# A change to a kernel

A Trainium2 kernel in raw Bass. Each change is traced through the code before it is run; then its result is given, and at the end why.

## The inputs

From the reference program:

~~~python
D_MODEL = 1024
BATCH = 1
SEQ = 512
DEPTH = 1
DEC_BATCH = 8
DEC_SEQ = 4
PAST_LEN = 2048
PAGE_SIZE = 128
HEAD_DIM = 64
NSA_HEADS = 8
NSA_KV_HEADS = 2
NSA_REP = NSA_HEADS // NSA_KV_HEADS
CMP_STRIDE = 16
CMP_BLOCK = 2 * CMP_STRIDE
CMP_HIDDEN = 2 * HEAD_DIM
SEL_BLOCK = 64
SEL_TOPN = 16
NSA_WINDOW = 512
NSA_QBLOCK = 64
DIL_HEADS = 4
DIL_CONFIGS = ((128, 1), (512, 4), (2048, 16))
N_DIL = 3
DIL_QBLOCK = 128
ROPE_THETA = 500000.0
ROPE_DIM = HEAD_DIM // 4
N_GROUPS = 4
EXPERTS_PER_GROUP = 8
N_EXPERTS = N_GROUPS * EXPERTS_PER_GROUP
EXPERT_TOPK = 2
EXPERT_FF = 256
MOE_BLOCK = 128
RMS_EPS = 1e-6
NSA_Q_DIM = NSA_HEADS * HEAD_DIM
NSA_KV_DIM = NSA_KV_HEADS * HEAD_DIM
DIL_DIM = DIL_HEADS * HEAD_DIM
SPLIT_POINTS = (NSA_Q_DIM,
                NSA_Q_DIM + 6 * NSA_KV_DIM,
                NSA_Q_DIM + 6 * NSA_KV_DIM + 3 * NSA_HEADS,
                NSA_Q_DIM + 6 * NSA_KV_DIM + 3 * NSA_HEADS + 3 * N_DIL * DIL_DIM)
~~~

The reference program's inputs, by name, type and shape:

~~~text
x_prompt: float32 [1, 512, 1024]
x_sample: float32 [8, 4, 1024]
cache_nsa_paged: float32 [1, 160, 128, 4, 2, 64]
cache_nsa_win: float32 [1, 8, 512, 2, 2, 64]
cache_dil_w128: float32 [1, 8, 128, 2, 4, 64]
cache_dil_w512: float32 [1, 8, 512, 2, 4, 64]
cache_dil_w2048: float32 [1, 8, 2048, 2, 4, 64]
page_table: int32 [8, 16]
norm_mix: float32 [1, 1024]
w_in: float32 [1, 1024, 5656]
cmp_pe_k: float32 [1, 32, 64]
cmp_w1_k: float32 [1, 2048, 128]
cmp_w2_k: float32 [1, 128, 64]
cmp_pe_v: float32 [1, 32, 64]
cmp_w1_v: float32 [1, 2048, 128]
cmp_w2_v: float32 [1, 128, 64]
w_branch_nsa: float32 [1, 512, 1024]
w_branch_dil: float32 [1, 256, 1024]
w_out: float32 [1, 1024, 1024]
norm_ffn: float32 [1, 1024]
router_grp_w: float32 [1, 1024, 4]
router_grp_b: float32 [1, 4]
router_exp_w: float32 [1, 1024, 32]
router_exp_b: float32 [1, 32]
expert_w_up: float32 [1, 32, 1024, 512]
expert_w_down: float32 [1, 32, 256, 1024]
norm_final: float32 [1024]
~~~

## The kernel

This version passes the check below. Parts that the changes do not touch are left out, as marked.

~~~python
import concourse.bass as bass
from concourse import mybir
from contextlib import ExitStack
import numpy as np
F32, I32, BF16 = mybir.dt.float32, mybir.dt.int32, mybir.dt.bfloat16
ALU, ACT, AX = mybir.AluOpType, mybir.ActivationFunctionType, mybir.AxisListType
P = 128
D = 1024
KD = D // P
TP, BS, SS = 512, 8, 4
TS = BS * SS
T = TP + TS
NT = TP // P
ROWS = [P] * NT + [TS]
# ... lines 15 to 36 left out
MAXOVER = (2 * T - 1) // BLK
# ... lines 38 to 62 left out
MERGE_RING = 3
class Link:
    def __init__(self, eng, sem, base=None):
        self.eng, self.sem, self.base, self.n = eng, sem, base, 0
    def __call__(self, ins):
        self.n += 1
        ins.then_inc(self.sem, 1)
        if self.base is None:
# ... lines 71 to 86 left out
class Program:
# ... lines 88 to 97 left out
    def ps(self, ctx, name, shape):
        return ctx.enter_context(self.nc.psum_tensor(name, shape, F32))
# ... lines 100 to 107 left out
            def _(sp):
                sp.nop()
# ... lines 110 to 112 left out
    def credit(self):
        with self.nc.Block() as block:
            @block.sync
            def _(sp):
                for s in self.uncredited:
# ... lines 118 to 129 stand in the diff
            s_ev = self.sem(f"{tag}_hT_written")
            s_rms = self.sem(f"{tag}_rms_ready")
            s_dve = self.sem(f"{tag}_dve_chain")
            s_st = self.sem(f"{tag}_h_stored")
            with nc.Block() as block:
                @block.sync
                def _(sp):
                    if on_sync is not None:
                        on_sync(sp)
                    if h_store is not None:
                        for t in range(NT + 1):
                            sp.wait_ge(s_h, t + 1)
                            sp.dma_start(h_store[t * P:t * P + ROWS[t], :], h[:ROWS[t], t, :]).then_inc(s_st, 16)
                        sp.wait_ge(s_st, 16 * (NT + 1))
                @block.scalar
                def _(act):
                    for t in range(NT + 1):
                        if s_x is not None:
# ... lines 148 to 153 left out
                        act.activation(ms[:ROWS[t], t:t + 1], ms[:ROWS[t], t:t + 1], ACT.Sqrt,
                                       bias=self.eps[:ROWS[t], :], scale=1.0 / D).then_inc(s_rms, 1)
                    if split is not None:
                        for t in range(NT + 1):
                            for half in range(2):
                                act.wait_ge(s_tp, 2 * t + half + 1)
                                act.copy(split[1](t)[:, 4 * half:4 * half + 4, :],
                                         tp[:, 2 * (t % 2) + half, :, :ROWS[t]]).then_inc(s_ev, 1)
                @block.gpsimd
                def _(pool):
                    if on_pool is not None:
                        on_pool(pool)
                def evacuate(dve, link, t):
                    n = ROWS[t]
                    if split is not None:
                        rest, whole = split
# ... lines 170 to 175 left out
                        dve.wait_ge(s_tp, 2 * t + half + 1)
                        dve.tensor_copy(hT[:, 4 * half:4 * half + 4, t * P:t * P + n],
                                        tp[:, 2 * (t % 2) + half, :, :n]).then_inc(s_ev, 1)
# ... lines 179 to 186 stand in the diff
                        dve.wait_ge(s_rms, t + 1)
                        inv = ms[:n, NT + 1 + t:NT + 2 + t]
                        link(dve.reciprocal(inv, ms[:n, t:t + 1]))
                        dve.scalar_tensor_tensor(h[:n, t, :], xt[:n, t, :], inv, gain[:n, :],
                                                 ALU.mult, ALU.mult).then_inc(s_h, 1)
# ... lines 192 to 203 stand in the diff
                        if t >= 2:
                            pe.wait_ge(s_ev, 2 * t - 2)
                        for k in range(KD):
                            ins = pe.transpose(tp[:, 2 * (t % 2) + k // 4, k % 4, :n],
                                               h[:n, t, k * P:(k + 1) * P], self.ident[:n, :n])
                            if k % 4 == 3:
                                ins.then_inc(s_tp, 1)
    def project(self, hT, hT_rest, w, wu, wr, s_w, rows, src, tables_loaded):
# ... lines 212 to 215 left out
        with ExitStack() as s:
# ... lines 217 to 223 left out
            self.s_mw = [self.sem(f"merge_w_loaded{j}") for j in range(MERGE_RING)]
            self.credit()
            with nc.Block() as block:
                @block.sync
                def _(sp):
# ... lines 229 to 236 left out
                    for m in range(MERGE_RING):
# ... lines 238 to 275 left out
                def _(act):
                    with act.Fori(0, TURNS) as i:
                        for u in range(2):
                            copies(act, 0, act.copy, s_act, u, i)
                    copies(act, 0, act.copy, s_act, 0, TURNS)
                @block.vector
                def _(dve):
                    def split(u, k):
                        dve.wait_ge(s_w[u], 16 * k + 16 + CREDIT)
                        upper_part(dve, wu[:, u], w[:, u]).then_inc(s_up, 1)
                        dve.wait_ge(s_up, 2 * k + u + 1 + CREDIT)
                        rest_part(dve, wr[:, u], w[:, u], wu[:, u]).then_inc(s_sp, 1)
                    split(0, 0)
                    with dve.Fori(0, TURNS) as i:
                        split(1, i)
                        copies(dve, 1, dve.tensor_copy, s_dve, 0, i)
                        split(0, i + 1)
                        copies(dve, 1, dve.tensor_copy, s_dve, 1, i)
                    copies(dve, 1, dve.tensor_copy, s_dve, 0, TURNS)
    def load_merge_w(self, sp, m):
        c = C_MRG + m * P
        sp.dma_start(self.merge_w[:, m % MERGE_RING], self.i["w_in"][0][:, c:c + P].rearrange("(k p) c -> p k c", p=P)
                     ).then_inc(self.s_mw[m % MERGE_RING], 16)
    def finish_rows(self, rows, qrot, src, kcT, vc, hT, hT_rest, sg):
# ... lines 300 to 302 left out
        with ExitStack() as s:
# ... lines 304 to 306 left out
            kp = self.ps(s, "pc_kp", [P, 512])
            b = self.compress_buffers(s, "pc", n, tp, hp, kp, self.lsem("pc_transposed"),
# ... lines 309 to 314 left out
            s_mu = self.sem("merge_w_upper_ready")
            s_ms = self.sem("merge_w_split")
            s_mm = self.sem("merge_half_summed")
# ... lines 318 to 323 stand in the diff
                def _(sp):
                    def next_merge_w(ms):
                        for m in ms:
                            sp.wait_ge(s_mm, 2 * (m - MERGE_RING) + 2)
# ... lines 328 to 359 left out
                def _(pe):
                    def merge_gate(m):
                        pe.wait_ge(s_ms, m + 1)
                        q = m % MERGE_RING
                        for half in range(2):
# ... lines 365 to 367 left out
                            tok = slice(half * HT, (half + 1) * HT)
                            for c in range(KD):
                                ins = product_of_parts(pe, mg[n % 3][:, 0:HT],
# ... lines 371 to 377 stand in the diff
                        merge_gate(m)
                @block.scalar
                def _(act):
# ... lines 381 to 389 left out
                    for t in range(NT + 1):
                        act.copy(qrot[:ROWS[t], t, :], rows[:ROWS[t], t, 0:QD]).then_inc(s_qc, 1)
                    for t in range(NT + 1):
# ... lines 393 to 398 stand in the diff
                    for j in range(2):
                        act.wait_ge(s_mst[j], 16 * KD)
                def rotate(eng, which, n, t, r):
# ... lines 402 to 420 left out
                def _(dve):
                    def split_merge_w(m):
                        q = m % MERGE_RING
                        dve.wait_ge(self.s_mw[q], 16 * (m // MERGE_RING) + 16)
                        if m >= MERGE_RING:
                            dve.wait_ge(s_mm, 2 * (m - MERGE_RING) + 2)
                        upper_part(dve, self.merge_w_upper[:, q], self.merge_w[:, q]).then_inc(s_mu, 1)
                        dve.wait_ge(s_mu, m + 1)
                        rest_part(dve, self.merge_w_rest[:, q], self.merge_w[:, q], self.merge_w_upper[:, q]).then_inc(s_ms, 1)
# ... lines 430 to 432 left out
                    def between_copies(kg):
                        if kg == 0:
                            rotate_dil(0)
                        else:
                            split_merge_w(kg + 2)
# ... lines 438 to 445 stand in the diff
                        rotate_dil(t)
                        split_merge_w(2 * t + 4)
                        split_merge_w(2 * t + 5)
                    for m in range(14, 2 * KD):
                        split_merge_w(m)
                @block.gpsimd
                def _(pool):
                    for t in range(NT + 1):
                        m = ROWS[t]
                        rotate(pool, 0, 2 * t, t, rows[:m, t, C_KS:C_KS + 4 * KVD].rearrange(
                            "p (a x h d) -> p a x h d", a=2, x=2, d=HD)[:, :, 0])
                        pool.wait_ge(s_qc, t + 1 + CREDIT)
                        pool.nop(nofuse=True)
                        rotate(pool, 0, 2 * t + 1, t, qrot[:m, t, :].rearrange("p (a h d) -> p a h d", a=1, d=HD))
# ... lines 460 to 468 left out
    def first_loads(self, rows, gain, w):
# ... lines 470 to 473 left out
        s_id, s_gain, s_eps = self.sem("identity_loaded"), self.sem("gain_loaded"), self.sem("eps_and_zeros_ready")
        s_cmp, s_m, s_c = self.sem("cmp_w_loaded"), self.sem("masks_loaded"), self.sem("tables_loaded")
        s_cast = self.sem("masks_cast")
        self.s_pages = self.sem("page_table_loaded")
        self.credit()
# ... lines 479 to 492 stand in the diff
                dve.memset(self.w2k[:, :, :], 0.0).then_inc(s_eps, 1)
        def load_tables(sp):
# ... lines 495 to 499 left out
                sp.dma_start(self.page_rows[c:P:8, 0, :], self.i["page_table"].rearrange("b p -> p b"),
                             allow_slow_non_contiguous=True).then_inc(self.s_pages, 16)
# ... lines 502 to 515 stand in the diff
                    ins = pe.matmul(bp[:, 64 + kv:65 + kv], self.w1[:, kv, j, :], self.peT[:, kv, j:j + 1],
                                    start=j == 0, stop=j == 15)
            ins.then_inc(s_bp, 1)
        def pe_copied(dve, bp):
            dve.wait_ge(s_bp, 1)
            dve.tensor_copy(self.peT[:, :, :], bp[:, 0:32].rearrange("p (a j) -> p a j", a=2)).then_inc(s_bd, 1)
        def bias_copied(dve, bp):
# ... lines 523 to 532 stand in the diff
        return self.ks[:parts, a:a + n]
    def r(self, name):
        a, n = R_AT[name]
# ... lines 536 to 539 left out
    def compress_buffers(self, s, tag, n, tp, hp, kp, s_tp, s_ev, tp_per=8, ev_per=4):
        b = dict(n=n, tp=tp, hp=hp, kp=kp, s_tp=s_tp, s_ev=s_ev, tp_per=tp_per, ev_per=ev_per)
# ... lines 542 to 548 left out
    def compress_pe(self, pe, b, src, call, src_ready, beside=None):
        n = b["n"]
        e0 = b["ev_per"] * call + b["ev_per"] - 4
        def transposes(kg):
            src_ready(kg)
            for half in range(2):
                pe.wait_ge(b["s_ev"][half], e0 + kg + CREDIT)
                for jj in range(4):
                    ins = pe.transpose(b["tp"][half][:, jj * n:(jj + 1) * n], src(kg, 4 * half + jj),
                                       self.ident[:n, :n])
                ins.then_inc(b["s_tp"], 1)
        def hidden(kg):
# ... lines 561 to 563 left out
            for j in range(16):
                ins = pe.matmul(b["hp"][kg % 2][:, 0:n - 1], self.w1[:, kg // 2, j, :],
# ... lines 566 to 568 left out
        for kg in range(4):
            if kg < 3:
                transposes(kg + 1)
            if beside is not None:
                beside(kg)
            hidden(kg)
        if beside is not None:
            beside(4)
        pe.wait_ge(b["s_g"], 4 * call + 4 + CREDIT)
        pe.wait_ge(b["s_out"], 2 * call + CREDIT)
        for g in range(2):
            pe.matmul(b["kp"][:, 0:n - 1], self.w2k[:, g, :], b["hid"][:, g, 0:n - 1], start=g == 0, stop=g == 1)
        for g in range(2):
            ins = pe.matmul(b["kp"][0:n - 1, P + g * HD:P + (g + 1) * HD], b["hid"][:, 2 + g, 0:n - 1],
# ... lines 583 to 593 left out
    def compress_act(self, act, b, call, beside=None):
# ... lines 595 to 602 left out
        for kg in range(4):
            if kg < 3:
                self.compress_copies(act, act.copy, b, 1, kg + 1, call)
            if beside is not None:
                beside(kg)
            gelu(kg)
    def compress_dve(self, dve, b, call, kT, v, beside=None):
        n = b["n"]
        for kg in range(4):
            self.compress_copies(dve, dve.tensor_copy, b, 0, kg, call)
            if beside is not None:
                beside(kg)
        dve.wait_ge(b["s_kv"], call + 1 + CREDIT)
        dve.tensor_copy(kT, b["kp"][:, 0:n - 1]).then_inc(b["s_out"], 1)
        dve.tensor_copy(v, b["kp"][0:n - 1, P:2 * P]).then_inc(b["s_out"], 1)
    def prompt_nsa(self, rows, qrot, kcT, vc, o_tok):
# ... lines 619 to 621 left out
        with ExitStack() as s:
# ... lines 623 to 664 left out
            with nc.Block() as block:
                @block.tensor
                def _(pe):
                    for j, c in enumerate((C_KS, C_KW)):
                        for t in range(NT):
                            ins = pe.transpose(PT[j][:, t * P:(t + 1) * P], rows[:, t, c:c + KVD], self.ident[:, :])
# ... lines 671 to 674 left out
                    with pe.Fori(0, REP) as r:
# ... lines 676 to 678 left out
                        for j in range(2):
                            for t in range(NT):
                                ins = pe.transpose(PT[j][:, t * P:(t + 1) * P], stq[:, j, t, :], self.ident[:, :])
# ... lines 682 to 700 left out
                        def trans(u):
                            g, i = divmod(u, NT)
                            pe.wait_ge(s_ex, U * r + u + 1 + CREDIT)
                            for j, copied in enumerate((s_pd, s_pa)):
                                pe.wait_ge(copied, U * r + u + CREDIT)
                                for kb in range(i + 1):
                                    ins = pe.transpose(PT[j][:, kb * P:(kb + 1) * P],
                                                       ex[:, u % 2, j, kb * P:(kb + 1) * P], self.ident[:, :])
                                ins.then_inc(s_t, 1)
                        def pv(u):
# ... lines 711 to 714 left out
                            for j, (c, copied) in enumerate(((C_VS, s_pd), (C_VW, s_pa))):
# ... lines 716 to 729 left out
                        for g in range(KVH):
                            ins = pe.transpose(CT[:, g, :],
                                               cx[:, g * NT:(g + 1) * NT, :].rearrange("p u c -> p (u c)"), self.ident[:, :])
# ... lines 733 to 740 left out
                def _(sp):
                    sp.dma_start(self.ks[:, :], self.c["sample"]).then_inc(s_ks, 16)
                    sp.wait_ge(s_z, 1 + CREDIT)
                    for i in range(NT):
                        sp.dma_start(vcz[32 * i:32 * i + NC, i, :], vc[:, :]).then_inc(s_vz, 16)
                    with sp.Fori(0, REP) as r:
                        sp.wait_ge(s_qt, 2 * r + 2 + CREDIT)
                        for j in range(BS // REP):
                            self.move_cache(sp, "cache_dil_w2048", "dil2048_sample", BS // REP * r + j)
                    sp.wait_ge(s_ks, 16 + CREDIT)
                @block.gpsimd
                def _(pool):
                    pool.memset(vcz[:, :, :], 0.0).then_inc(s_z, 1)
                    pool.memset(cx[:, :, :], 0.0).then_inc(s_z, 1)
                    pool.memset(qT[:, :, :, :], 0.0).then_inc(s_z, 1)
                    with pool.Fori(0, REP) as r:
                        pool.wait_ge(s_qt, 2 * r + CREDIT)
                        pool.nop(nofuse=True)
                        for j, src in ((1, qrot), (0, rows)):
                            q = src[:, 0:NT, 0:QD].rearrange("p t (g x) -> p t g x", g=KVH)[:, :, :, bass.ds(r * HD, HD)]
                            pool.tensor_copy(stq[:, j].rearrange("p t (g d) -> p t g d", g=KVH), q).then_inc(s_st, 1)
# ... lines 762 to 855 left out
    def prompt_dilated(self, rows, o_tok):
# ... lines 857 to 859 left out
        with ExitStack() as s:
# ... lines 861 to 887 left out
            with nc.Block() as block:
                @block.sync
                def _(sp):
                    with sp.Fori(0, 2) as jp:
                        sp.wait_ge(s_qt, 6 * jp + 6 + CREDIT)
                        for j in range(BS // 2):
                            for src, dst in (("cache_dil_w512", "dil512_sample"), ("cache_dil_w128", "dil128_sample"),
                                             ("cache_nsa_win", "nsa_win_sample")):
                                self.move_cache(sp, src, dst, BS // 2 * jp + j)
                    sp.wait_ge(self.s_rows_out, 16 * self.n_rows_out)
                @block.gpsimd
                def _(pool):
                    pool.memset(qT[:, :, :, :], 0.0).then_inc(s_z, 1)
                    with pool.Fori(0, 2) as jp:
                        pool.wait_ge(s_qt, 6 * jp + CREDIT)
                        pool.nop(nofuse=True)
                        for g in range(3):
                            for qk in range(2):
                                c = col_q(g) + qk * DD
                                pool.tensor_copy(stq[:, qk, g], rows[:, 0:NT, bass.ds(c + jp * P, P)]).then_inc(s_st, 1)
                @block.tensor
                def _(pe):
                    pe.wait_ge(s_z, 1 + CREDIT)
                    with pe.Fori(0, 2) as jp:
                        pe.wait_ge(s_pc[0], 2 * U * jp + CREDIT)
                        pe.wait_ge(s_pc[1], U * jp + CREDIT)
                        for m in range(6):
# ... lines 915 to 918 left out
                            for t in range(NT):
                                ins = pe.transpose(PT[:, m % 2, t * P:(t + 1) * P], stq[:, qk, g, t, :], self.ident[:, :])
# ... lines 921 to 936 left out
                        def trans(u):
                            hh, i = divmod(u, NT)
                            pe.wait_ge(s_ex, U * jp + u + 1 + CREDIT)
                            for g in (1, 2, 0):
# ... lines 941 to 947 left out
                                for a in range(len(blocks(i, g))):
                                    ins = pe.transpose(out[:, a * P:(a + 1) * P], ex[:, u % 2, g, a * P:(a + 1) * P],
                                                       self.ident[:, :])
                                ins.then_inc(s_t, 1)
                        def pv(u):
# ... lines 953 to 956 left out
                            for g in (1, 2, 0):
                                kb = blocks(i, g)
                                c = col_q(g) + 2 * DD
                                for a, b in enumerate(kb):
# ... lines 961 to 1045 left out
    def prompt_outputs_transposed(self, o_tok, oT):
# ... lines 1047 to 1049 left out
        with ExitStack() as s:
# ... lines 1051 to 1053 left out
            with nc.Block() as block:
                @block.tensor
                def _(pe):
                    for c in range(C):
                        if c >= 2:
                            pe.wait_ge(s_ev, c - 1)
                        for t in range(NT):
                            ins = pe.transpose(tp[:, c % 2, t * P:(t + 1) * P], o_tok[:, t, c * P:(c + 1) * P], self.ident[:, :])
                        ins.then_inc(s_tp, 1)
                @block.vector
                def _(dve):
                    dve.wait_ge(self.s_pages, 8 * 16)
                    dve.tensor_scalar(ix[:, 1, :], ix[:, 0, :], float(PAGE // STRIDE), self.k("chunk_in_page"),
                                      ALU.mult, ALU.add).then_inc(s_ix, 1)
                    for c in range(C):
                        dve.wait_ge(s_tp, c + 1)
                        dve.tensor_copy(oT[:, c, 0:TP], tp[:, c % 2, :]).then_inc(s_ev, 1)
    def sample_queries(self, rows, qrot):
# ... lines 1072 to 1074 left out
        with ExitStack() as s:
# ... lines 1076 to 1087 left out
            jobs = [(tl, j, kind, src) for tl in range(2) for j, (kind, src) in enumerate(srcs)]
            turned = [n for n, job in enumerate(jobs) if job[2] != "gate"]
            def turns_before(n):
                return sum(m < n for m in turned)
            with nc.Block() as block:
                @block.tensor
                def _(pe):
                    cols = [C_KS, C_KW] + [col_q(g) + DD + ch * P for g in range(3) for ch in range(2)]
                    for j, c in enumerate(cols):
                        ins = pe.transpose(nk[:, j, :], rows[:TS, t, c:c + P], self.ident[:TS, :TS])
                    ins.then_inc(s_nk, 1)
                    for n in range(len(jobs) + 2):
# ... lines 1100 to 1105 left out
                        if n - 2 in turned:
# ... lines 1107 to 1111 left out
                            for ch in range(1 if kind == "nsa" else 2):
                                ins = pe.transpose(tr[before % 2][:, ch * P:(ch + 1) * P],
                                                   (red[:, m % 4, :] if kind == "nsa" else row[:, m % 4, ch * P:(ch + 1) * P]),
                                                   self.ident[:, :])
                            ins.then_inc(s_tr, 1)
                @block.scalar
                def _(act):
                    for m in turned:
                        tl, j, kind, _ = jobs[m]
                        before = turns_before(m)
                        act.wait_ge(s_tr, before + 1)
                        if kind == "nsa":
                            act.copy(self.qT_nsa[:, tl, j, :], tr[before % 2][:, 0:P]).then_inc(s_cp, 1)
                        else:
                            act.copy(self.qT_dil[:, tl, 2 * (j - 2):2 * (j - 2) + 2, :],
                                     tr[before % 2][:, 0:2 * P].rearrange("p (a r) -> p a r", a=2)).then_inc(s_cp, 1)
# ... lines 1128 to 1155 left out
                def _(pool):
                    pool.tensor_copy(self.vnew[:, 0:KVD], rows[:TS, t, C_VS:C_VS + KVD]).then_inc(s_vn, 1)
                    pool.tensor_copy(self.vnew[:, KVD:2 * KVD], rows[:TS, t, C_VW:C_VW + KVD]).then_inc(s_vn, 1)
                    for g in range(3):
                        c = col_q(g) + 2 * DD
                        pool.tensor_copy(self.vnew[:, 2 * KVD + g * DD:2 * KVD + (g + 1) * DD],
                                         rows[:TS, t, c:c + DD]).then_inc(s_vn, 1)
    def sample_dilated(self, oT):
# ... lines 1164 to 1167 left out
        with ExitStack() as s:
# ... lines 1169 to 1215 left out
            with nc.Block() as block:
                @block.sync
                def _(sp):
                    with sp.Fori(0, 2) as i:
                        for b in range(4):
                            n = i * 4 + b
                            sp.wait_ge(s_pv[b], i + CREDIT)
                            sp.nop(nofuse=True)
                            sp.dma_start(kv12[:, b, 0], caches[1][bass.ds(n, 1)].rearrange("o (c j) x -> c (o j) x", j=4)).then_inc(s_l1[b], 16)
                            sp.dma_start(kv12[:, b, 1], caches[2][bass.ds(n, 1)].rearrange("o (c j) x -> c (o j) x", j=16)[:, 0:SS, :]).then_inc(s_ld[b], 16)
                            sp.dma_start(kvw[:, b], win[bass.ds(n, 1)].rearrange("o (c j) x -> c (o j) x", j=4)).then_inc(s_ld[b], 16)
                            sp.dma_start(kv0[:, b], caches[0][bass.ds(n, 1)].rearrange("o c x -> c (o x)")).then_inc(s_ld[b], 16)
                @block.tensor
                def _(pe):
                    with pe.Fori(0, 2) as i:
# ... lines 1231 to 1279 left out
                        pe.transpose(tq[0:TS, 3 * P:4 * P], ew[:, 512:544], self.ident[:, :]).then_inc(s_tp2, 1)
# ... lines 1281 to 1314 left out
                def _(act):
                    with act.Fori(0, 2) as i:
                        copies(act, act.copy, 1, i)
                        act.wait_ge(s_nm, i + 1 + CREDIT)
                        act.activation(e[:, :], e[:, :], ACT.Exp, bias=st[:, 2:3], scale=SCALE, accum_out=st[:, 4:5])
                        act.activation(ew[:, :], ew[:, :], ACT.Exp, bias=st[:, 3:4], scale=SCALE,
                                       accum_out=st[:, 5:6]).then_inc(s_ex, 1)
                        act.wait_ge(s_tp2, 3 * i + 2 + CREDIT)
                        act.copy(pTw[:, :], tp[1][:, :]).then_inc(s_pt, 1)
                        act.wait_ge(s_tp2, 3 * i + 3 + CREDIT)
                        act.copy(pTn[:, :, :], tq[0:TS, :].rearrange("p (a r) -> p a r", a=4)).then_inc(s_pt, 1)
# ... lines 1326 to 1368 left out
    def sample_nsa(self, oT):
# ... lines 1370 to 1375 left out
        with ExitStack() as s:
# ... lines 1377 to 1396 left out
            kp = self.ps(s, "sn_kp", [P, 512])
# ... lines 1398 to 1427 left out
            with nc.Block() as block:
# ... lines 1429 to 1457 left out
                def _(pe):
                    with pe.Fori(0, 2) as i:
# ... lines 1460 to 1489 left out
                        for q in (4, 0, 1, 2, 3):
# ... lines 1491 to 1494 left out
                            if q == 4:
                                pe.transpose(tp[0][0:N1, 0:P], C[:, :], self.ident[:, :]).then_inc(s_t, 1)
# ... lines 1497 to 1502 left out
                        pe.transpose(mc[0:TS, 0:P], S[:, PAST:KEYS], self.ident[:, :]).then_inc(s_t, 1)
# ... lines 1504 to 1589 left out
                        link(dve.tensor_tensor(big[:, 1, :], big[:, 1, :], k("before"), ALU.mult))
# ... lines 1591 to 1635 left out
    def mix(self, oT, x2, gain, places, wu, wd):
# ... lines 1637 to 1640 left out
        with ExitStack() as s:
# ... lines 1642 to 1654 left out
            s_gain = self.sem("ffn_gain_loaded")
# ... lines 1656 to 1660 left out
            with nc.Block() as block:
                @block.sync
                def _(sp):
# ... lines 1664 to 1675 left out
                    sp.dma_start(gain[:, :], self.i["norm_ffn"][0].partition_broadcast(P)).then_inc(s_gain, 16)
# ... lines 1677 to 1679 left out
                    sp.dma_start(bias[:, 0:NG], self.i["router_grp_b"][0].partition_broadcast(P)).then_inc(self.s_router, 16)
                    sp.dma_start(bias[:, NG:NG + NE], self.i["router_exp_b"][0].partition_broadcast(P)).then_inc(self.s_router, 16)
# ... lines 1682 to 1689 left out
                def _(pe):
                    for m in range(KD):
                        if m % HK == 0:
                            pe.wait_ge(s_w[m // HK], 32)
                        for p, (c0, n) in enumerate(products):
# ... lines 1695 to 1715 left out
                def _(pool):
                    pool.memset(self.no_token[:, :], NOBODY).then_inc(s_z, 1)
# ... lines 1718 to 1738 left out
            return s_gain
    def route(self, h2T, wt, dest, blk, turns):
# ... lines 1741 to 1744 left out
        with ExitStack() as s:
# ... lines 1746 to 1761 left out
            sq = sb("before", [P, NE, NE])
# ... lines 1763 to 1783 left out
            with nc.Block() as block:
                @block.tensor
                def _(pe):
                    pe.wait_ge(self.s_router, 80)
                    for t in range(NTT):
                        for k in range(KD):
                            ins = pe.matmul(ps[:, t, :], h2T[:, k, t * P:(t + 1) * P], wr[:, k, :], start=k == 0, stop=k == KD - 1)
                    ins.then_inc(s_l, 1)
                    pe.wait_ge(s_oh, 1)
                    for t in range(NTT + 1):
                        for u in range(min(t, NTT)):
                            ins = pe.matmul(pp[:, t, :], r("ones"), both[:, u, :], start=u == 0, stop=t == NTT and u == NTT - 1)
                        if t < NTT:
                            ins = pe.matmul(pp[:, t, :], r("earlier"), both[:, t, :], start=t == 0, stop=True)
                    ins.then_inc(s_pp, 1)
                @block.scalar
                def _(act):
                    act.wait_ge(s_sub, 1)
                    act.activation(gx[:, :, :], gx[:, :, :], ACT.Exp).then_inc(s_e, 1)
                    act.wait_ge(s_sub, 2)
                    act.activation(sc[:, 5, :], sc[:, 5, :], ACT.Exp).then_inc(s_e, 1)
                @block.vector
                def _(dve):
# ... lines 1807 to 1844 left out
                    for j in range(2, -(-T // BLK)):
# ... lines 1846 to 1868 left out
                def _(pool):
                    pool.wait_ge(s_ds, 2)
                    pool.wait_ge(self.s_zs, 16)
                    for t in range(NT + 1):
                        for j in range(2):
                            pool.indirect_dma_start(self.tok_d, bass.IndirectOffsetOnAxis(ap=dest[:ROWS[t], j, t:t + 1], axis=0),
                                                    self.token_ids[:ROWS[t], t, j, :], None).then_inc(self.s_sc, 16)
    def experts(self, wu, wd, blk, turns):
# ... lines 1877 to 1879 left out
        with ExitStack() as s:
            ix = self.sb(s, "ex_tokens", [P, 2, 2], I32)
            iy = self.sb(s, "ex_places", [P, 2, 2], I32)
            hg = self.sb(s, "ex_h", [P, 2, D])
# ... lines 1884 to 1887 left out
            ys = self.sb(s, "ex_y", [P, 2, D])
# ... lines 1889 to 1909 left out
            with nc.Block() as block:
# ... lines 1911 to 1935 left out
                def _(pool):
                    def gather(q, k):
# ... lines 1938 to 1942 left out
                        pool.indirect_dma_start(hg[:, q, :], None, self.h2_d,
                                                bass.IndirectOffsetOnAxis(ap=ix[:, q, 0:1], axis=0),
                                                bounds_check=T - 1, oob_is_err=False).then_inc(s_hg[q], 16)
                    def scatter(q, k):
# ... lines 1947 to 1955 left out
                        pool.indirect_dma_start(self.y_d, bass.IndirectOffsetOnAxis(ap=iy[:, q, 1:2], axis=0), ys[:, q, :], None,
                                                bounds_check=2 * T - 1, oob_is_err=False).then_inc(s_y[q], 16)
# ... lines 1958 to 1976 left out
                def _(pe):
                    def turn_h(q, k):
                        pe.wait_ge(s_hg[q], 16 * k + 16)
                        for half in range(2):
                            pe.wait_ge((s_hd, s_ha)[half], 2 * k + q + CREDIT)
                            pe.nop(nofuse=True)
                            for c in range(4 * half, 4 * half + 4):
                                ins = pe.transpose(tp[:, half, (c % 4) * P:(c % 4 + 1) * P], hg[:, q, c:D:KD], self.ident[:, :])
                            ins.then_inc((s_t0, s_th[q])[half], 1)
                    def up_proj(q, k):
# ... lines 1987 to 1989 left out
                        for c in range(KD):
                            for u, r in enumerate(sides):
                                ins = pe.matmul(up_ps[r, q, :], hT[:, q, c, r], wu[:, q, u, c, :], start=c == 0, stop=c == KD - 1)
                        ins.then_inc(s_up[q], 1)
                    def turn_act(q, k):
# ... lines 1995 to 1997 left out
                        for c in range(2):
                            ins = pe.transpose(tq[:, c * P:(c + 1) * P], ac[:, q, c:FF:2], self.ident[:, :])
                        ins.then_inc(s_ta, 1)
                    def down_proj(q, k):
# ... lines 2002 to 2005 left out
                        for half in range(2):
                            for c in range(2):
                                for u, r in enumerate(sides):
# ... lines 2009 to 2057 left out
                def _(dve):
# ... lines 2059 to 2064 left out
                    def copy_y(q, k):
                        dve.wait_ge(s_dn[q], k + 1 + CREDIT)
                        dve.wait_ge(s_y[q], 16 * k + 16)
                        dve.tensor_copy(ys[:, q, 512:D], dn_ps[:, 1, :]).then_inc(s_yd, 1)
# ... lines 2069 to 2081 left out
    def finish(self, x2, wt):
# ... lines 2083 to 2085 left out
        with ExitStack() as s:
            yg = self.sb(s, "fi_y", [P, NT + 1, 2, D])
            gain = self.sb(s, "fi_gain", [P, D])
            sq = self.sb(s, "fi_sq", [P, D])
# ... lines 2090 to 2094 left out
            with nc.Block() as block:
                @block.vector
                def _(dve):
                    link = Link(dve, s_d)
                    def norm(t):
# ... lines 2100 to 2102 left out
                        dve.scalar_tensor_tensor(x2[:n, t, :], x2[:n, t, :], ms[:n, 1, t:t + 1], gain[:n, :],
# ... lines 2104 to 2119 left out
                def _(act):
                    for t in range(NT + 1):
                        n = ROWS[t]
                        act.wait_ge(s_x, t + 1)
                        act.activation(sq[:n, :], x2[:n, t, :], ACT.Square, accum_out=ms[:n, 0, t:t + 1]).then_inc(s_sq, 1)
                        act.wait_ge(s_sq, t + 1)
                        act.activation(ms[:n, 0, t:t + 1], ms[:n, 0, t:t + 1], ACT.Sqrt, bias=self.eps[:n, :],
                                       scale=1.0 / D).then_inc(s_r, 1)
                @block.sync
                def _(sp):
                    for t in range(NT + 1):
                        sp.dma_start(yg[:ROWS[t], t, :, :], self.y_d[2 * t * P:2 * (t * P + ROWS[t]), :].rearrange("(r j) f -> r j f", j=2)
                                     ).then_inc(s_y[t], 16)
                    sp.dma_start(gain[:, :], self.i["norm_final"].partition_broadcast(P)).then_inc(s_g, 16)
                    for t in range(NT + 1):
                        sp.wait_ge(s_o, t + 1)
                        sp.dma_start(y_out[t], x2[:ROWS[t], t, :]).then_inc(s_st, 16)
                    sp.wait_ge(s_st, 16 * (NT + 1))
                    sp.wait_ge(self.s_moved, 16 * self.n_moved)
def shape_constants():
# ... lines 2140 to 2159 left out
    return {"route": route_constants(), "sample": sample_constants(), "cos_sin": cs, "masks": masks, "ident": np.eye(P, dtype=np.float32)}
# ... lines 2161 to 2197 left out
def route_constants():
# ... lines 2199 to 2205 left out
    put("is_token", r + P * np.arange(NT + 1)[None] < T)
# ... lines 2207 to 2216 left out
def decoder_layer(nc, ins, consts, outs):
    with ExitStack() as ctx:
        p = Program(nc, ins, consts, outs, ctx)
        p.merge_d = nc.dram_tensor("merge_gates_scratch", (2 * KD, P, T), F32).ap()
        p.h2_d = nc.dram_tensor("h2_scratch", (T, D), F32).ap()
        p.y_d = nc.dram_tensor("y_scratch", (2 * T, D), F32).ap()
# ... lines 2223 to 2227 left out
        p.ident = p.sb(ctx, "ident", [P, P])
        p.eps = p.sb(ctx, "eps", [P, 1])
        p.merge_w_rest = p.parts_place("merge_w_rest", [P, MERGE_RING, KD, P])
        p.merge_w = p.place_at("merge_w", [P, MERGE_RING, KD, P])
        oT = p.sb(ctx, "oT", [P, (QD + DD) // P, T])
        sample = ctx.enter_context(ExitStack())
        hT_rest = p.parts_place("hT_rest", [P, KD, T])
# ... lines 2235 to 2247 left out
        p.w1 = p.sb(sample, "cmp_w1", [P, 2, 16, P])
# ... lines 2249 to 2253 left out
        p.qT_dil = p.sb(dilated, "qT_dil", [P, 2, 6, P])
# ... lines 2255 to 2258 left out
        rows = p.sb(rows_life, "rows", [P, NT + 1, C_MRG])
# ... lines 2260 to 2263 left out
        p.merge_w_upper = p.parts_place("merge_w_upper", [P, MERGE_RING, KD, P], skip=4 * QR)
# ... lines 2265 to 2268 left out
        vc = p.sb(rows_life, "prompt_vc", [NCH_P - 1, KVD])
        with ExitStack() as source:
            pc_src = p.sb(source, "prompt_cmp_source", [NCH_P, 4, STRIDE, HD])
# ... lines 2272 to 2278 stand in the diff
                split = (hT_rest, lambda t: rows[:, t, 0:KD * ROWS[t]].rearrange("p (k r) -> p k r", k=KD))
                p.norm_transpose("mix", rows[:, :, 0:D], rows[:, :, D:2 * D], rows[:, 2, 2 * D:3 * D], gain,
                                 s_x, s_gain, hT, split=split, **beside)
                p.project(hT, hT_rest, w, w_upper, w_rest, s_w, rows, pc_src, tables_loaded)
            staged = p.qT_dil[:, :, :, :].rearrange("p t a r -> p (t a r)")[:, 0:2 * T].rearrange("p (j t) -> p j t", j=2)
# ... lines 2284 to 2295 left out
        x2 = p.sb(ctx, "x2", [P, NT + 1, D])
# ... lines 2297 to 2303 left out
        wd = p.sb(ctx, "ex_w_down", [P, 2, 2, 2, D])
        with ExitStack() as s:
# ... lines 2306 to 2309 left out
            gain = p.sb(s, "gain_ffn", [P, D])
            s_gain = p.mix(oT, x2, gain, mixing, wu, wd)
            h2T = p.sb(s, "h2T", [P, KD, (NT + 1) * P])
            h2 = p.sb(s, "h2", [P, NT + 1, D])
            squares = p.sb(s, "ffn_squares", [P, D])
            p.norm_transpose("ffn", x2, h2, squares, gain, None, s_gain, h2T, h_store=p.h2_d,
                             on_pool=lambda pool: pool.memset(h2T[:, :, T:(NT + 1) * P], 0.0))
# ... lines 2317 to 2319 left out
OUTS = [
    ("y_prompt", (1, TP, D)), ("y_sample", (BS, SS, D)),
# ... lines 2322 to 2327 left out
INS = ["x_prompt", "x_sample", "cache_nsa_paged", "cache_nsa_win", "cache_dil_w128", "cache_dil_w512",
       "cache_dil_w2048", "page_table", "norm_mix", "w_in", "cmp_pe_k", "cmp_w1_k", "cmp_w2_k", "cmp_pe_v",
# ... lines 2330 to 2349 left out
~~~

## The check

Each version is built for the chip and then run in the instruction-level simulator with its race detector on. The run must end, and the outputs must be finite and agree with the reference within bounds. A version can fail by a data race, a semaphore race, a deadlock, NaN or inf, wrong values, a read of memory that it has not written, or a refusal by the build. The simulator fills memory that was never written with NaN and refuses most reads of bytes that still belong to an earlier tile. The race detector takes semaphore waits and drains, with what follows from them, as order. Queue order serves between TensorE's matmuls and transposes, except in the row-tile case below; on another engine it does not order a compute instruction's write after an earlier compute instruction's read, whatever the distance. It also counts as data races, when nothing orders them, two engines on one PSUM bank and 32-partition quadrant, reads included; two matmuls from different row tiles of one tiling mode into one bank and quadrant; and two Pool instructions in which different Q7 cores both read or both write the same 16 partitions, the cores being counted from each operand's start partition. A wait on an engine's compute instruction covers its earlier compute instructions. Most reads of SBUF or PSUM bytes last written under another tensor's name are refused, padding included.

## Change 1, to the kernel above

~~~diff
--- before.py
+++ after.py
@@ -118,12 +118,11 @@
                     sp.sem_inc(s, CREDIT)
         self.uncredited = []
     def norm_transpose(self, tag, xt, h, sq, gain, s_x, s_gain, hT, h_store=None, on_sync=None, on_pool=None,
-                       beside_pe=None, beside_dve=None, split=None):
+                       s_ident=None, split=None):
         nc = self.nc
         with ExitStack() as s:
             ms = self.sb(s, f"{tag}_ms", [P, 2 * (NT + 1)])
             tp = self.ps(s, f"{tag}_tp", [P, 4, 4, P])
-            bp = self.ps(s, f"{tag}_beside_ps", [P, 512]) if beside_pe else None
             s_sq = self.sem(f"{tag}_squares_summed")
             s_h = self.sem(f"{tag}_h_ready")
             s_tp = self.sem(f"{tag}_transposed")
@@ -179,8 +178,6 @@
                 @block.vector
                 def _(dve):
                     link = Link(dve, s_dve)
-                    if beside_dve is not None:
-                        beside_dve[0](dve, bp)
                     dve.wait_ge(s_gain, 16)
                     for t in range(NT + 1):
                         n = ROWS[t]
@@ -192,12 +189,8 @@
                         if t > 0:
                             evacuate(dve, link, t - 1)
                     evacuate(dve, link, NT)
-                    if beside_dve is not None:
-                        beside_dve[1](dve, bp)
                 @block.tensor
                 def _(pe):
-                    if beside_pe is not None:
-                        beside_pe(pe, bp)
                     for t in range(NT + 1):
                         n = ROWS[t]
                         pe.wait_ge(s_h, t + 1)
@@ -318,6 +311,7 @@
             s_sg = self.sem("merge_gate_half_ready")
             s_mst = [self.sem(f"merge_gates_stored{j}") for j in range(2)]
             HT = T // 2
+            pe_rows_turned, pe_copied, bias_pe, bias_copied, bias_ready = self.bias_steps
             self.credit()
             with nc.Block() as block:
                 @block.sync
@@ -371,7 +365,9 @@
                                                        (self.merge_w_upper[:, q, c, :], self.merge_w_rest[:, q, c, :]),
                                                        (hT[:, c, tok], hT_rest[:, c, tok]), c == 0, c == KD - 1)
                             ins.then_inc(s_mm, 1)
+                    pe_rows_turned(pe, kp)
                     merge_gate(0)
+                    bias_pe(pe, kp)
                     self.compress_pe(pe, b, lambda kg, j: src[:, kg, 2 * j:2 * j + 2, :].rearrange("c a d -> c (a d)"), 0,
                                      lambda kg: None, lambda kg: merge_gate(kg + 1))
                     for m in range(6, 2 * KD):
@@ -393,6 +389,7 @@
                         g = rows[:ROWS[t], t, C_GATE:C_DIL]
                         act.activation(g, g, ACT.Sigmoid).then_inc(s_gt, 1)
                     merge_sigmoid(0)
+                    bias_ready(act)
                     self.compress_act(act, b, 0, lambda kg: merge_sigmoid(kg + 1))
                     for m in range(5, 2 * KD):
                         merge_sigmoid(m)
@@ -438,8 +435,11 @@
                         if kg == 3:
                             rotate_dil(1)
                             split_merge_w(6)
-                    for m in range(MERGE_RING):
-                        split_merge_w(m)
+                    split_merge_w(0)
+                    pe_copied(dve, kp)
+                    split_merge_w(1)
+                    split_merge_w(2)
+                    bias_copied(dve, kp)
                     self.compress_dve(dve, b, 0, kcT, vc, between_copies)
                     split_merge_w(7)
                     for t in range(2, NT + 1):
@@ -479,14 +479,12 @@
         with nc.Block() as block:
             @block.sync
             def _(sp):
-                sp.dma_start(self.ident[:, :], self.c["ident"]).then_inc(s_id, 16)
-                for kv, name in enumerate("kv"):
-                    sp.dma_start(self.pe_rows[:, kv, :], self.i[f"cmp_pe_{name}"][0].rearrange("(j a) d -> j (a d)", a=2)).then_inc(s_cmp, 16)
-                    sp.dma_start(self.w1[:, kv], self.i[f"cmp_w1_{name}"][0].rearrange("(j p) h -> p j h", p=P)).then_inc(s_cmp, 16)
                 for t in range(NT + 1):
                     sp.dma_start(rows[:ROWS[t], t, 0:D], self.x_src[t]).then_inc(s_x[t], 16)
-                sp.dma_start(gain, self.i["norm_mix"][0].partition_broadcast(P)).then_inc(s_gain, 16)
-                sp.wait_ge(s_id, 16)
+            @block.scalar
+            def _(act):
+                act.dma_start(gain, self.i["norm_mix"][0].partition_broadcast(P)).then_inc(s_gain, 16)
+                act.dma_start(self.ident[:, :], self.c["ident"]).then_inc(s_id, 16)
             @block.vector
             def _(dve):
                 dve.memset(self.eps[:, :], EPS).then_inc(s_eps, 1)
@@ -502,14 +500,18 @@
             for g in range(2):
                 sp.dma_start(self.w2k[:, g, g * HD:(g + 1) * HD], self.i["cmp_w2_k"][0]).then_inc(s_c, 16)
             sp.dma_start(self.w2v[:, :], self.i["cmp_w2_v"][0]).then_inc(s_c, 16)
+            for kv, name in enumerate("kv"):
+                sp.dma_start(self.pe_rows[:, kv, :], self.i[f"cmp_pe_{name}"][0].rearrange("(j a) d -> j (a d)", a=2)).then_inc(s_cmp, 16)
+                sp.dma_start(self.w1[:, kv], self.i[f"cmp_w1_{name}"][0].rearrange("(j p) h -> p j h", p=P)).then_inc(s_cmp, 16)
         def tables_loaded(sp):
             sp.wait_ge(s_c, 4 * 16)
+            sp.wait_ge(s_cmp, 4 * 16)
         s_bp, s_bd = self.sem("cmp_bias_by_pe"), self.sem("cmp_bias_by_dve")
-        def bias_pe(pe, bp):
-            pe.wait_ge(s_cmp, 4 * 16)
+        def pe_rows_turned(pe, bp):
             for kv in range(2):
                 ins = pe.transpose(bp[:, kv * 16:kv * 16 + 16], self.pe_rows[:, kv, :], self.ident[:16, :16])
             ins.then_inc(s_bp, 1)
+        def bias_pe(pe, bp):
             pe.wait_ge(s_bd, 1)
             for kv in range(2):
                 for j in range(16):
@@ -523,10 +525,14 @@
             dve.wait_ge(s_bp, 2)
             dve.tensor_copy(self.pe_bias[:, :], bp[:, 64:66]).then_inc(s_bd, 1)
         def cast_masks(pool):
+            pool.wait_ge(s_id, 16)
             pool.wait_ge(s_m, 16)
             pool.tensor_copy(self.ident_b[:, :], self.ident[:, :]).then_inc(s_cast, 1)
             pool.tensor_copy(self.masks_b[:, :], self.masks_f).then_inc(s_cast, 1)
-        beside = dict(on_sync=load_tables, on_pool=cast_masks, beside_pe=bias_pe, beside_dve=(pe_copied, bias_copied))
+        def bias_ready(act):
+            act.wait_ge(s_bd, 2)
+        self.bias_steps = pe_rows_turned, pe_copied, bias_pe, bias_copied, bias_ready
+        beside = dict(on_sync=load_tables, on_pool=cast_masks, s_ident=s_id)
         return s_w, s_x, s_gain, beside, tables_loaded
     def k(self, name, parts=P):
         a, n = K_AT[name]
@@ -2272,7 +2278,7 @@
             hT = p.sb(source, "hT_upper", [P, KD, T], F32R)
             with ExitStack() as s:
                 p.masks_f, gain = rows[:, 0, 2 * D:2 * D + MASKS_WIDTH], rows[:, 1, 2 * D:3 * D]
-                p.pe_rows = rows[0:16, 3, 2 * D:2 * D + 2 * P].rearrange("p (a c) -> p a c", a=2)
+                p.pe_rows = p.qT_dil[0:16, :, :, :].rearrange("p t a r -> p (t a r)")[:, 2 * T:2 * T + 2 * P].rearrange("p (a c) -> p a c", a=2)
                 w_rest = p.parts_place("w_in_rest", [P, 2, KD, WCH])
                 w = p.sb(s, "w_in_chunk", [P, 2, KD, WCH])
                 s_w, s_x, s_gain, beside, tables_loaded = p.first_loads(rows, gain, w)
~~~

### Trace

1. Hunks in order.
 - Signature: `beside_pe`/`beside_dve` go, `s_ident=None` comes; PSUM `bp` goes.
 - Vector and tensor bodies of `norm_transpose`: the three beside calls go.
 - `finish_rows`: unpacks `self.bias_steps`. PE gets `pe_rows_turned(pe, kp)` and `bias_pe(pe, kp)`, ACT gets `bias_ready(act)`, DVE gets `pe_copied` and `bias_copied`, all over bank `kp`, `s_bp` and `s_bd`.
 - `first_loads`: gain and ident DMAs move to the ACT queue; `pe_rows` and `w1` loads leave; `sp.wait_ge(s_id, 16)` goes.
 - `load_tables` gains the four `s_cmp` loads, and `tables_loaded` waits for them.
 - The bias helper is split in two. `cast_masks` waits on `s_id`; `beside` carries `s_ident=s_id`.
 - `p.pe_rows` becomes a view of `qT_dil`.

2. `pe_rows` place. `qT_dil` holds 2*6*128 = 1536 elements per partition. T = 544, so the view takes 1088 to 1344, inside the tensor, on partitions 0 to 15. `staged` takes 0 to 1088, so the two are disjoint. The split into `a=2` by 128 matches a `(j a) d -> j (a d)` row of 128 and 16 rows. `qT_dil` is made at line 2255, before the view at 2275. The writer and the reader use one tensor name. The old place in `rows` is no longer needed, and the new one survives `project`, which writes `rows`.

3. Loads of `pe_rows` and `w1`. Four DMAs each add 16 to `s_cmp`, and `sp.wait_ge(s_cmp, 4 * 16)` is the full sum, so neither partial completions nor order between the DMAs matters. The wait sits in `tables_loaded`, which is handed to `project`. That is a block before `finish_rows`, where `self.w1` and `self.pe_rows` are first read. The call site inside `project` is left out; the passing code relied on it in the same way for `s_c`. The PE no longer needs its own `s_cmp` wait if the block boundary orders the engines.

4. Can the bias handshake in `finish_rows` stall?
 - PE: `pe_rows_turned` has no wait and sets `s_bp` = 1. `merge_gate(0)` needs `s_ms` >= 1, which DVE `split_merge_w(0)` supplies first. Then `bias_pe` waits `s_bd` >= 1.
 - DVE: after `split_merge_w(0)`, `pe_copied` waits `s_bp` >= 1 and raises `s_bd` to 1. Splits 1 and 2 need only the loaded ring slots, because m < 3 skips the `s_mm` wait. `bias_copied` waits `s_bp` >= 2, which comes from `bias_pe`, and raises `s_bd` to 2.
 - ACT: `merge_sigmoid(0)` follows `merge_gate(0)`, then `s_bd` >= 2.
 No cycle is visible. Each of the two semaphores has one incrementing engine.

5. Bank `kp`. PE writes columns 0:32, DVE reads them after `s_bp` = 1, and PE writes 64:66 only after `s_bd` = 1. DVE then reads after `s_bp` = 2. The next PE write is in `compress_pe`, behind `pe.wait_ge(b["s_g"], 4 * call + 4 + CREDIT)`. Those increments come from gelus on ACT that stand after `bias_ready`, hence after DVE's second copy. Between these accesses `merge_gate` uses `mg`, another tensor, and the Trainium skill's PSUM page requires ordering only per bank and quadrant. Each bias column runs 16 matmuls with `start` at j = 0. The second column's start clears bits of a column already finished, so no sum is lost.

6. `pe_bias` is read by the gelus. DVE writes it in `bias_copied`, and ACT waits `s_bd` >= 2 before `compress_act`. `peT` is written by DVE and read by PE after `s_bd` >= 1. Both are ordered.

7. Credit: do `s_bp` and `s_bd`, created after `self.credit()` in `first_loads`, pick up CREDIT before their raw waits? `self.sem` is left out, but `s_ms`, `s_mm` and `self.s_mw` are made by `self.sem` before a `credit()` and waited on raw, while credited ones such as `pc_transposed` are made by `lsem`. So no offset is expected.

8. Gain. ACT issues the DMA into `rows[:, 1, 2D:3D]`, adding 16 to `s_gain`. DVE keeps `dve.wait_ge(s_gain, 16)` before `scalar_tensor_tensor`. ACT is a legal HWDGE issuer, and fp32 to fp32 needs no cast. This part is ordered.

9. Who orders the ident load before its readers? Writer: `act.dma_start(self.ident[:, :], self.c["ident"]).then_inc(s_id, 16)`. Formerly `sp.wait_ge(s_id, 16)` ended the `first_loads` block, so every engine of later blocks came after it. That wait is removed. The remaining waits on `s_id` must carry the order.
 - Pool: `pool.wait_ge(s_id, 16)` in `cast_masks` covers `ident_b`.
 - PE in `norm_transpose`: `pe.transpose(tp[...], h[...], self.ident[:n, :n])`, with t = 0 as its first trip, n = 128.

10. The PE body after the change, read in full: `for t in range(NT + 1)`, `n = ROWS[t]`, `pe.wait_ge(s_h, t + 1)`, then `if t >= 2: pe.wait_ge(s_ev, 2 * t - 2)`, then the transposes. The diff shows lines 192 to 203 and the kernel shows the rest, so nothing is hidden here. `s_ident` appears in the signature and in the `beside` dict only. Omitted lines are unchanged and could not name a new parameter. At t = 0 PE waits only for `s_h` >= 1.

11. Does `s_h` bring the ident with it? DVE increments it after `s_gain` >= 16 and `s_rms` >= 1; the latter comes from ACT, behind `s_x`. `s_gain` and `s_x` are other DMAs' semaphores. The gain DMA is issued before the ident on the same queue, yet the Trainium skill's DMA page says DMAs through one engine are not ordered, and that only the full completion count says the data landed. Even a queue order would place gain ahead of ident, the wrong way round. ACT's presence in the chain proves only that the ident DMA was issued.

12. Might the block's end cover it? The old explicit wait and the separate `s_x` and `s_gain` waits in the next block show that DMA completion is carried by semaphores. Here an engine drain says nothing of the ident data still moving in the SDMA engines. Pool's wait runs in the same block as PE, and nothing printed passes from Pool to PE there. Later blocks are ordered through Pool; the nine or so transposes at t = 0 and those after it are not.

13. Which form does it take? The ident is 64 KiB and is queued around the time of the `x` loads, while PE's first transpose comes after a whole square, root and multiply. By simulated time the bytes have probably landed, so NaN or an unwritten read is less likely than the detector's report of a DMA write to `ident` unordered with a PE read.

14. Weighing: the bias move holds together in place, order and counts. The unused `s_ident` leaves the first PE reads of `ident` without any semaphore order on every schedule. The forecast is a data race on `ident` between its load and the transposes of `norm_transpose("mix")`; an unwritten read is the weaker alternative.

Verdict before the run: it fails with a data race (chance of passing: 4 in 100).

### Result

The version failed with a data race.

~~~text
RaceCondition: Single-core race (core 0)
READ(ident) without proper synchronization with prior op WRITE(ident) that updates identity_loaded to 16, but this READ only waited on identity_loaded >= 0. The prior op is SDMA packets on HWDGE queue of Activation (qActDynamicHW) engines 0,1,2,3,4,5,6,7,8,9,10,11,12,13,14,15 (#1 on engine 0).
Prior Instruction I-83 : ACT DMACopy out=[dt.float32@ident_set:[[128, 128], [1, 128]]] in=[dt.float32@const_ident_set:[[128, 128], [1, 128]]] queue=qActDynamicHW mode=Copy oob_is_err=True cce_op=AluOpType.bypass single_packet=False ant_dge_precooked=True  update:S[identity_loaded]+=16
Current Instruction I-222 :  PE Matmult wait:S[mix_h_ready]>=1 out=[dt.float32@mix_tp_set:[[2048, 128], [1, 128]]] in=[dt.float32@ident_set:[[128, 128], [1, 128]], dt.float32@rows_set+1024:[[18040, 128], [1, 128]]] start_tensor_calc=True stop_tensor_calc=True is_transpose=True tile_size=(128, 128) tile_position=(0, 0) 
~~~

## Trying a fix

Steps 9 to 11 found this: I-83 is ACT's load updating `identity_loaded` to 16; I-222, PE's first transpose, waits only for `mix_h_ready` >= 1, hence the counted 0. PE must wait for 16 itself, through the unused `s_ident`; `ffn` passes none.

~~~diff
--- before.py
+++ after.py
@@ -192,4 +192,6 @@
                 @block.tensor
                 def _(pe):
+                    if s_ident is not None:
+                        pe.wait_ge(s_ident, 16)
                     for t in range(NT + 1):
                         n = ROWS[t]
~~~

The wait precedes every transpose of the mix call, and only the ident load raises that semaphore, by 16, so the count is complete and reachable; Pool already waits for the same raw value. No storage is added. PE's later reads follow its own wait. The remaining risk is a second fault in the moved bias steps or in left-out lines, which the race hid; the printed order there holds, so a pass is likely. Chance of passing: 90 in 100.

The patched version passed the check.

The pass confirms that PE's missing wait was the race, and that the moved bias steps hold in the simulator; the patched version was not run on a chip. The patch cures the fault: PE holds its first transpose until the identity has landed. It gives up only PE's start before that load, and keeps the rest of the change. PE need not wait itself, as the try said it must: restoring SP's wait would also serve, but would again hold the end of the `first_loads` block.

## Why change 1 failed

A DMA's semaphore shows that its data has landed only at the full increment, as the Trainium skill's DMA page says; after this change PE, which reads the data, had that count neither itself nor through another engine that waited for it. Before the change `sp.wait_ge(s_id, 16)` held the end of the `first_loads` block until that count, which covered PE. On a chip the same order is missing, so PE could read stale identity values. Whether the load loses that race in practice is not run.

The trace in hindsight. The forecast was right, and steps 9 to 11 decided it. Step 12's "the nine or so transposes at t = 0" is false: `for k in range(KD)` with KD = 8 gives 8. Step 2's "made at line 2255" is off by one: the left-out markers put `p.qT_dil` at line 2254, still before the view, so nothing turns on it. The failure settles step 12's doubt whether the block's end covers the load: it does not. It also settles step 13, with a race report and no unwritten read. Step 3 rested on the left-out call of `tables_loaded`, step 5 on the left-out body of `gelu`, and step 7 on the left-out `self.sem`; the pass of the patched version supports all three in the simulator.

To carry over. When a DMA's completion wait is removed or moved, check that each engine reading the buffer is still ordered after the full count, by its own wait or through another engine that waited. A semaphore that is only passed as a parameter orders nothing until some engine waits on it.
